# A change to a kernel

A Trainium2 kernel in Tile for eight cores. Each change is traced through the code before it is run; then its result is given, and at the end why.

## The inputs

From the reference program:

~~~python
D_MODEL = 1024
BATCH = 1
SEQ = 1024
DEPTH = 1
N_META = 16
GRID_W = 64
EPS = 1e-6
MLA_HEADS = 8
MLA_NOPE = 128
MLA_ROPE = 64
MLA_V = 128
MLA_Q_RANK = 256
MLA_KV_RANK = 256
MLA_WIDTH = MLA_HEADS * MLA_V
ROPE_BASE = 10000.0
Q_BLOCK = 128
NA_HEADS = 16
NA_HEAD_DIM = 64
NA_WIDTH = NA_HEADS * NA_HEAD_DIM
NA_WIN_R = 8
NA_WIN_C = 16
D_INNER = MLA_WIDTH + NA_WIDTH
IN_SIZES = (MLA_Q_RANK, MLA_KV_RANK, MLA_ROPE, MLA_WIDTH, NA_WIDTH, NA_WIDTH, NA_WIDTH, NA_WIDTH)
D_IN_PROJ = sum(IN_SIZES)
kernel_name = "hybrid_mla_neighbourhood_attention_encoder_layer"
_drawn_inputs = setup_float32
def setup_float32(seed: int = 0) -> dict:
    key = jax.random.key(0)
    ks = jax.random.split(key, 20)
    f32 = jnp.float32
    def nrm(k, shape, scale):
        return jax.random.normal(k, shape, f32) * scale
    def gain(k, shape):
        return 1.0 + 0.05 * jax.random.normal(k, shape, f32)
    return {
        "x": jax.random.normal(ks[0], (BATCH, SEQ, D_MODEL), f32),
        "meta_tokens": nrm(ks[1], (N_META, D_MODEL), 1.0),
        "norm_w": gain(ks[2], (DEPTH, D_MODEL)),
        "w_in": nrm(ks[3], (DEPTH, D_MODEL, D_IN_PROJ), D_MODEL ** -0.5),
        "q_lat_norm_w": gain(ks[4], (DEPTH, MLA_Q_RANK)),
        "kv_lat_norm_w": gain(ks[5], (DEPTH, MLA_KV_RANK)),
        "w_uq": nrm(ks[6], (DEPTH, MLA_Q_RANK, MLA_HEADS * (MLA_NOPE + MLA_ROPE)), MLA_Q_RANK ** -0.5),
        "w_ukv": nrm(ks[7], (DEPTH, MLA_KV_RANK, MLA_HEADS * (MLA_NOPE + MLA_V)), MLA_KV_RANK ** -0.5),
        "mla_qn_w": gain(ks[8], (DEPTH, MLA_NOPE)),
        "mla_qpe_w": gain(ks[9], (DEPTH, MLA_ROPE)),
        "mla_kn_w": gain(ks[10], (DEPTH, MLA_NOPE)),
        "mla_kpe_w": gain(ks[11], (DEPTH, MLA_ROPE)),
        "na_q_norm_w": gain(ks[12], (DEPTH, NA_HEAD_DIM)),
        "na_k_norm_w": gain(ks[13], (DEPTH, NA_HEAD_DIM)),
        "na_rel_bias": nrm(ks[14], (DEPTH, NA_HEADS, 2 * NA_WIN_R - 1, 2 * NA_WIN_C - 1), 0.5),
        "na_meta_bias": nrm(ks[15], (DEPTH, NA_HEADS, N_META), 0.5),
        "w_out": nrm(ks[16], (DEPTH, D_INNER, D_MODEL), D_INNER ** -0.5),
    }
def setup_float32(seed=0):
    import zlib
    import numpy as np
    out = dict(_drawn_inputs(seed))
    spreads = {}
    factors = {'norm_w': 7.907,
     'q_lat_norm_w': 8.0,
     'kv_lat_norm_w': 8.0,
     'mla_qn_w': 8.0,
     'mla_qpe_w': 8.0,
     'mla_kn_w': 8.0,
     'mla_kpe_w': 8.0,
     'na_q_norm_w': 8.0,
     'na_k_norm_w': 8.0,
     'na_meta_bias': 5.907}
    for name, (base, spread) in spreads.items():
        noise = np.random.default_rng([zlib.crc32(name.encode()), seed]).standard_normal(out[name].shape)
        drawn = base * np.exp(spread * noise) if base else spread * noise
        out[name] = jnp.asarray(drawn.astype(out[name].dtype))
    for name, factor in factors.items():
        out[name] = (out[name] * factor).astype(out[name].dtype)
    return out
def setup_inputs():
    return {k: jnp.asarray(v).astype(jnp.bfloat16) for k, v in setup_float32(0).items()}
~~~

## The kernel

This version passes the check below. Lines that stand in the diff are not repeated here, as marked.

~~~python
import numpy as np
import ml_dtypes
import concourse.bass as bass
from concourse import mybir
from concourse import replica_groups as RG
from contextlib import ExitStack
ALU = mybir.AluOpType
AF = mybir.ActivationFunctionType
AX = mybir.AxisListType
BF = mybir.dt.bfloat16
FH = mybir.dt.float16
F32 = mybir.dt.float32
EPS = 1e-6
ALL = [list(range(8))]
def input_shard_spec():
    C = ("core_a", "core_b", "hbm")
    return {
        "x": (None, C, None),
        "w_uq": (None, None, C),
        "w_ukv": (None, None, C),
        "na_rel_bias": (None, C, None, None),
        "na_meta_bias": (None, C, None),
    }
def _tables():
    pos = np.arange(1040, dtype=np.float64)
    inv = 10000.0 ** (-(np.arange(0, 64, 2, dtype=np.float64) / 64))
    ang = pos[:, None] * inv[None]
    cos, sin = np.cos(ang), np.sin(ang)
    rope = np.concatenate([cos, cos, -sin, sin], 1).astype(np.float32)
    ident = np.eye(128)
    anti = np.zeros((64, 192))
    for d in range(31):
        anti[d, 78 - d] = 1
        anti[32 + d, 142 - d] = 1
    c = np.arange(64)
    c0 = np.clip(c - 8, 0, 48)
    ok = (c[None, :] >= c0[:, None]) & (c[None, :] < c0[:, None] + 16)
    m = np.where(ok, 0.0, -30000.0)
    mask = np.concatenate([m, m], 0)
# ... lines 40 to 46 stand in the diff
    w_in, w_out = ins["w_in"], ins["w_out"]
    out = outs[0]
    rope_np, const_np = _tables()
    rope_d = nc.inline_tensor(rope_np, name="rope_tab")
    const_d = nc.inline_tensor(const_np, name="const_tab")
    sdma, gdma, adma = nc.sync.dma_start, nc.gpsimd.dma_start, nc.scalar.dma_start
    pid_s = nc.sync.partition_id()
    def bcast(src, n):
        return bass.AP(tensor=src.tensor, offset=src.offset, ap=[[0, 128], [1, n]])
    def row(src):
        return src.rearrange("(a b) -> a b", a=1)
    with ExitStack() as st:
        cp = st.enter_context(tc.sbuf_pool(name="const", bufs=1))
        wk = st.enter_context(tc.sbuf_pool(name="work", bufs=3))
        sp_ = st.enter_context(tc.psum_pool(name="s", bufs=4))
        tpp = st.enter_context(tc.psum_pool(name="tp", bufs=2))
        op_ = st.enter_context(tc.psum_pool(name="op", bufs=2))
        def T(shape, dt, name):
            return cp.tile(shape, dt, name=name)
        def S(shape=(128, 512)):
            return sp_.tile(list(shape), F32, name="s")
        def O(shape):
            return op_.tile(list(shape), F32, name="o")
        def TP(dt):
            return tpp.tile([128, 8, 128], dt, name="tp")
# ... lines 72 to 188 stand in the diff
            nc.vector.tensor_scalar(wq2[:, 1:2], vec[:, 6:7], vec[:, 7:8], 8.0, ALU.mult, ALU.mult)
# ... lines 190 to 268 stand in the diff
            nc.gpsimd.tensor_copy(XI[:, hh, 0:576], Xf[:, hh, 3 * 64:12 * 64])
            nc.gpsimd.tensor_copy(XI[:, hh, 576:592], mb[:, hh, :])
# ... lines 271 to 293 stand in the diff
            nc.vector.tensor_reduce(ms[0:p], jk[0:p], AX.X, ALU.add)
            r = wk.tile([128, 4], F32, name="r4")
            nc.gpsimd.tensor_tensor(r[0:p], ms[0:p], mhalf[0:p, 0:4], op=ALU.pow)
            nc.vector.tensor_tensor(dst.rearrange("p (a b) -> p a b", b=64), pb.rearrange("p (a b) -> p a b", b=64),
                                    r[0:p].unsqueeze(2).to_broadcast([p, 4, 64]), op=ALU.mult)
# ... lines 299 to 305 stand in the diff
            nc.scalar.copy(Vx[64:80, i, :, 0:64], vm_src)
        tp = TP(FH)
# ... lines 308 to 327 stand in the diff
                    nc.tensor.transpose(tp[:, i, :], qkn[:, t - 3 + i, 0:128], identh)
                    nc.tensor.transpose(tp[:, 4 + i, :], qkn[:, t - 3 + i, 128:256], identh)
                sl = slice((t - 3) * 128, (t + 1) * 128)
# ... lines 331 to 336 stand in the diff
        mq = T([128, 9, 2, 128], FH, "mq")
        qpr = T([128, 8, 64], F32, "qpr")
        def up_proj(t):
            p = 128 if t < 8 else 16
            src = every[:, t] if t < 8 else msn
            jk = jkm[t % 2]
            pb = S([128, 448])
            if t < 8:
                for b in range(2):
                    nc.tensor.matmul(pb[:, 0:192], lhsT=src[:, b, :], rhs=wuq[:, b, :], start=b == 0, stop=b == 1)
            for b in range(2):
                mm = nc.tensor.matmul(pb[0:p, 192:448], lhsT=src[:, 2 + b, 0:p], rhs=wukv[:, b, :], start=b == 0, stop=b == 1)
            if t == 0:
                for d in late2:
                    after(mm, d)
            ms = wk.tile([128, 4], F32, name="ms4")
            r = wk.tile([128, 4], F32, name="r4")
            qk = pb[:, 0:384].rearrange("p (a b) -> p a b", b=192)[:, :, 0:128]
            if t < 8:
                nc.scalar.activation(jk[:, 0:2, 0:128], qk, AF.Square)
                nc.scalar.activation(jk[:, 2, 0:64], pb[:, 128:192], AF.Square)
                nc.vector.tensor_reduce(ms[:, 0:3], jk[:], AX.X, ALU.add)
                nc.gpsimd.tensor_tensor(r[:, 0:3], ms[:, 0:3], mhalf[:, 0:3], op=ALU.pow)
                nc.vector.tensor_tensor(mq[:, t], qk, r[:, 0:2].unsqueeze(2).to_broadcast([128, 2, 128]), op=ALU.mult)
                nc.scalar.activation(qpr[:, t, :], pb[:, 128:192], AF.Copy, scale=r[:, 2:3])
            else:
                nc.scalar.activation(jk[0:p, 1, 0:128], pb[0:p, 192:320], AF.Square)
                nc.vector.tensor_reduce(ms[0:p, 1:2], jk[0:p, 1, :], AX.X, ALU.add)
                nc.gpsimd.tensor_tensor(r[0:p, 1:2], ms[0:p, 1:2], mhalf[0:p, 0:1], op=ALU.pow)
                nc.vector.tensor_scalar(mq[0:p, t, 1, :], pb[0:p, 192:320], r[0:p, 1:2], None, ALU.mult)
            nc.scalar.copy(Vm[0:p, t, 0:128], pb[0:p, 320:448])
            if t == 8:
                tp = TP(FH)
                nc.tensor.transpose(tp[:, 0, 0:16], mq[0:16, 8, 1, :], identh[0:16, 0:16])
                nc.vector.tensor_copy(knT[:, 1024:1040], tp[:, 0, 0:16])
            elif t % 4 == 3:
                rope_apply(qpe[:, t - 3:t + 1, 0:64], qpr[:, t - 3:t + 1, :], rope_q[:, t - 3:t + 1, :], 128, 4)
                sl = slice((t - 3) * 128, (t + 1) * 128)
                tp = TP(FH)
                for i in range(4):
                    nc.tensor.transpose(tp[:, i, :], mq[:, t - 3 + i, 0, :], identh)
                    nc.tensor.transpose(tp[:, 4 + i, :], mq[:, t - 3 + i, 1, :], identh)
                nc.vector.tensor_scalar(qnT[:, sl], tp[:, 0:4, :].rearrange("p a b -> p (a b)"), wq2[:, 0:1], None, ALU.mult)
                nc.scalar.copy(knT[:, sl], tp[:, 4:8, :].rearrange("p a b -> p (a b)"))
                tp = TP(FH)
                for i in range(4):
                    nc.tensor.transpose(tp[:, i, :], qpe[:, t - 3 + i, :], identh)
                nc.scalar.copy(qpT[:, sl], tp[:, 0:4, :].rearrange("p a b -> p (a b)"))
        yT = [T([128, 8, 128], BF, f"yT{i}") for i in range(2)]
        yr = [T([128, 8, 128], BF, f"yr{i}") for i in range(2)]
        cnt = {"i": 0, "e": 0}
        EDGE = {0: 7, 1: 5, 6: 3, 7: 1}
        def na_tile(t):
            edge = t in EDGE
            t0 = min(max(t - 2, 0), 4)
            lhs = qT[:, t * 128:(t + 1) * 128]
            o2 = O([128, 2, 65])
            sb2 = S([128, 2, 80])
            for hh in range(2):
                sa = S()
                nc.tensor.matmul(sa[:], lhsT=lhs, rhs=kTz[:, hh, t0 * 128:t0 * 128 + 512], start=True, stop=True)
                if not edge:
                    nc.tensor.matmul(sb2[:, hh, 0:64], lhsT=lhs, rhs=kTz[:, hh, t0 * 128 + 512:t0 * 128 + 576], start=True, stop=True)
                nc.tensor.matmul(sb2[:, hh, 64:80], lhsT=lhs, rhs=kTz[:, hh, 1024:1040], start=True, stop=True)
                sbias = wk.tile([128, 592], F32, name="sbias")
                nm = wk.tile([128, 3], F32, name="nm")
                if edge:
                    n = 528
                    b1, b2 = Xf[:, hh, EDGE[t] * 64:EDGE[t] * 64 + 512], mb[:, hh, :]
                    s2 = sb2[:, hh, 64:80]
                else:
                    n = 592
                    b1, b2 = XI[:, hh, 0:512], XI[:, hh, 512:592]
                    s2 = sb2[:, hh, :]
                nc.vector.tensor_tensor_reduce(sbias[:, 0:512], sa[:], b1, -1.0, 3.0e38, ALU.add, ALU.min, nm[:, 0:1])
                nc.vector.tensor_tensor_reduce(sbias[:, 512:n], s2, b2, -1.0, 3.0e38, ALU.add, ALU.min, nm[:, 1:2])
                nc.vector.tensor_tensor(nm[:, 2:3], nm[:, 0:1], nm[:, 1:2], op=ALU.min)
                if edge:
                    P = PNE[cnt["e"] % NP]
                    cnt["e"] += 1
                else:
                    P = PNI[cnt["i"] % NP]
                    cnt["i"] += 1
                nc.scalar.activation(P[:, 0:n], sbias[:, 0:n], AF.Exp, bias=nm[:, 2:3], scale=-1.0)
                tp = TP(BF)
                for j in range(5):
                    nc.tensor.transpose(tp[:, j, :], P[:, j * 128:(j + 1) * 128], ident)
                PT = wk.tile([128, 5, 128], BF, name="ptn")
                if hh == 0:
                    nc.vector.tensor_copy(PT[:], tp[:, 0:5, :])
                else:
                    nc.scalar.copy(PT[:], tp[:, 0:5, :])
                for j in range(5):
                    rhs = Vna[:, t0 + j, hh, :] if j < 4 else Vx[:, 4 if edge else t - 2, hh, :]
                    nc.tensor.matmul(o2[:, hh, :], lhsT=PT[:, j, :], rhs=rhs, start=j == 0, stop=j == 4)
            ri = wk.tile([128, 2], F32, name="ri")
            nc.vector.reciprocal(ri[:], o2[:, :, 64:65].rearrange("p a b -> p (a b)"))
            y = wk.tile([128, 128], BF, name="yn")
            yo = wk.tile([128, 128], F32, name="yo")
            for hh in range(2):
                nc.scalar.activation(yo[:, hh * 64:hh * 64 + 64], o2[:, hh, 0:64], AF.Copy, scale=ri[:, hh:hh + 1])
            nc.gpsimd.tensor_tensor(y[:], yo[:], gs[:, t, 128:256], op=ALU.mult)
            tp = TP(BF)
            last = nc.tensor.transpose(tp[:, 0, :], y[:], ident)
            nc.vector.tensor_copy(yT[0][:, t, :], tp[:, 0, :])
            return last
        smx = T([128, 8, 16], F32, "smx")
        nmx = T([128, 8], F32, "nmx")
        def mla_meta():
            ob = O([128, 8, 16])
            for t in range(8):
                ql = slice(t * 128, (t + 1) * 128)
                nc.tensor.matmul(ob[:, t, :], lhsT=qnT[:, ql], rhs=knT[:, 1024:1040], start=True, stop=False)
                nc.tensor.matmul(ob[:, t, :], lhsT=qpT[:, ql], rhs=msn[:, 4, :], start=False, stop=True)
            nc.scalar.copy(smx[:], ob[:])
            nc.vector.tensor_reduce(nmx[:], smx[:], AX.X, ALU.max, negate=True)
        def mla_tile(t):
            ql = slice(t * 128, (t + 1) * 128)
            sc = [S(), S()]
            for c in range(2):
                nc.tensor.matmul(sc[c][:], lhsT=qnT[:, ql], rhs=knT[:, c * 512:(c + 1) * 512], start=True, stop=False)
            for c in range(2):
                nc.tensor.matmul(sc[c][:], lhsT=qpT[:, ql], rhs=every[:, c * 4:(c + 1) * 4, 4, :], start=False, stop=True)
            nm = wk.tile([128, 3], F32, name="nm")
            for c in range(2):
                nc.vector.tensor_reduce(nm[:, c:c + 1], sc[c][:], AX.X, ALU.max, negate=True)
            nc.vector.scalar_tensor_tensor(nm[:, 2:3], nm[:, 0:1], nm[:, 1:2], nmx[:, t:t + 1], ALU.min, ALU.min)
            P = PM[t % 2]
            for c in range(2):
                nc.scalar.activation(P[:, c * 512:(c + 1) * 512], sc[c][:], AF.Exp, bias=nm[:, 2:3])
            nc.scalar.activation(P[:, 1024:1040], smx[:, t, :], AF.Exp, bias=nm[:, 2:3])
            PT = wk.tile([128, 9, 128], BF, name="ptm")
            for h in range(2):
                n = 4 + h
                tp = TP(BF)
                for j in range(n):
                    nc.tensor.transpose(tp[:, j, :], P[:, (h * 4 + j) * 128:(h * 4 + j + 1) * 128], ident)
                if h == 0:
                    nc.scalar.copy(PT[:, 0:4, :], tp[:, 0:4, :])
                else:
                    nc.vector.tensor_copy(PT[:, 4:9, :], tp[:, 0:5, :])
            o2 = O([128, 129])
            for j in range(9):
                nc.tensor.matmul(o2[:], lhsT=PT[:, j, :], rhs=Vm[:, j, :], start=j == 0, stop=j == 8)
            ri = wk.tile([128, 2], F32, name="ri")
            nc.vector.reciprocal(ri[:, 0:1], o2[:, 128:129])
            y = wk.tile([128, 128], BF, name="yn")
            yo = wk.tile([128, 128], F32, name="yo")
            nc.scalar.activation(yo[:], o2[:, 0:128], AF.Copy, scale=ri[:, 0:1])
            nc.gpsimd.tensor_tensor(y[:], yo[:], gs[:, t, 0:128], op=ALU.mult)
            tp = TP(BF)
            last = nc.tensor.transpose(tp[:, 0, :], y[:], ident)
            nc.vector.tensor_copy(yT[1][:, t, :], tp[:, 0, :])
            return last
        def a2a(i):
            with tc.collective(replica_groups=ALL, shared_outs=[yr[i][:]], sems=1) as cc:
# ... lines 493 to 508 stand in the diff
        with tc.issue_after(lastn.ins):
            pbs = [S([128, 256]) for q in range(4)]
            for q in range(4):
                for R in range(8):
                    nc.tensor.matmul(pbs[q][:], lhsT=yr[1][:, R, :], rhs=wo[:, R, q * 256:(q + 1) * 256], start=R == 0, stop=False)
        o_v = out[0].rearrange("(a p) b -> p a b", p=128)
        for q in range(4):
            pq = pbs[q][:]
            for R in range(8):
                nc.tensor.matmul(pq, lhsT=yr[0][:, R, :], rhs=wo[:, 8 + R, q * 256:(q + 1) * 256], start=False, stop=R == 7)
            nc.vector.tensor_tensor(res[q][:], pq, x_own[:, q * 256:(q + 1) * 256], op=ALU.add)
        with tc.collective(replica_groups=ALL, shared_outs=[fin], sems=4) as cc:
            for arm in tc.SwitchCoreId(engines=[mybir.EngineType.Pool], n=128):
                me = arm.logical % 8
                base = arm.logical - me
                dst = RG.logical_to_physical_core_id(base, 0)
                ad = RG.CoreAddress.from_physical(dst)
                masks = [RG.get_dma_mask_from_physical(RG.logical_to_physical_core_id(base + q, 0), dst) for q in range(8)]
                for q in range(4):
                    cc.remote_dma(finq[q][:, me, :], res[q][:], remote_sem=cc.sems[q], pid=ad.pnc, routing_id=ad.rid, dma_engine_mask=masks[me])
                if me == 0:
                    for q in range(4):
                        cc.wait_inc(cc.sems[q], sum(bin(m).count("1") for m in masks), acquire=[finq[q]])
        for q in range(4):
            sdma(out=o_v[:, :, q * 256:(q + 1) * 256], in_=finq[q])
~~~

## The check

Each version is built for the chip and then run in the instruction-level simulator with its race detector on. The run must end, and the outputs must be finite and agree with the reference within bounds. A version can fail by a data race, a semaphore race, a deadlock, NaN or inf, wrong values, a read of memory that it has not written, or a refusal by the build. The simulator fills memory that was never written with NaN and refuses most reads of bytes that still belong to an earlier tile. Tile gives a tile its slot at its first write; tiles of one tag take their slots in the order in which the code first writes them, while other ready work may be reordered; a deadlock over slots is found when the kernel is built.

## Change 1, to the kernel above

~~~diff
--- before.py
+++ after.py
@@ -40,7 +40,10 @@
     b = lambda a: np.ascontiguousarray(a).astype(ml_dtypes.bfloat16)
     anti_p = np.zeros((128, 192))
     anti_p[0:64] = anti
-    const = np.concatenate([b(ident), ident.astype(np.float16).view(ml_dtypes.bfloat16), b(mask), b(anti_p)], 1)
+    rope_m = np.zeros((128, 128), np.float32)
+    rope_m[0:16] = rope[0:16]
+    const = np.concatenate([b(ident), ident.astype(np.float16).view(ml_dtypes.bfloat16), b(mask), b(anti_p),
+                            rope_m.view(ml_dtypes.bfloat16)], 1)
     return rope, np.ascontiguousarray(const)
 def kernel(tc, ins, outs):
     nc = tc.nc
@@ -72,117 +75,151 @@
         def after(first, then):
             tc.add_manual_dep(then.ins, first.ins.name,
                               mybir.DependencyInfo(mybir.DependencyClass.Sync, mybir.DependencyReason.DATA))
+        E = mybir.EngineType
+        manual = tc.manual_schedule(engines={E.PE, E.DVE, E.Activation, E.Pool, E.SP})
+        manual.__enter__()
         x_own = T([128, 1024], BF, "x_own")
         sdma(out=x_own[:], in_=ins["x"][0])
-        const = T([128, 512], BF, "const")
+        const = T([128, 768], BF, "const")
         adma(out=const[:], in_=const_d[:])
         ident = const[:, 0:128]
         identh = const[:, 128:256].bitcast(FH)
         mask = const[:, 256:320]
         anti = const[0:64, 320:512]
+        rope_m = const[0:16, 512:768].bitcast(F32).unsqueeze(1)
         nw8 = T([8, 128], BF, "nw8")
         sdma(out=nw8[:], in_=ins["norm_w"][0].rearrange("(k p) -> k p", p=128))
+        wl = T([128, 8, 576], BF, "wl")
+        w_v = w_in[0].rearrange("(k p) c -> p k c", p=128)
+        sdma(out=wl[:, 0:4, :], in_=w_v[:, 0:4, 0:576])
+        vst = T([8, 128], BF, "vst")
         rst = T([30, 64], BF, "rst")
         nc.vector.memset(rst[:], 0.0)
         rel_v = ins["na_rel_bias"][0].rearrange("h r c -> (h r) c")
         sdma(out=rst[:, 0:31], in_=rel_v)
         sdma(out=rst[:, 32:63], in_=rel_v)
-        wl = T([128, 8, 576], BF, "wl")
-        w_v = w_in[0].rearrange("(k p) c -> p k c", p=128)
-        for k in range(0, 8, 4):
-            sdma(out=wl[:, k:k + 4, :], in_=w_v[:, k:k + 4, 0:576])
+        sdma(out=wl[:, 4:8, :], in_=w_v[:, 4:8, 0:576])
+        sdma(out=vst[0:2, :], in_=ins["q_lat_norm_w"][0].rearrange("(k p) -> k p", p=128))
+        sdma(out=vst[2:4, :], in_=ins["kv_lat_norm_w"][0].rearrange("(k p) -> k p", p=128))
         rope_own = T([128, 1, 128], F32, "rope_own")
         sdma(out=rope_own[:, 0, :], in_=rope_d[bass.ds(pid_s * 128 + 16, 128), :])
-        pew = T([128, 2, 64], BF, "pew")
-        sdma(out=pew[:, 1, :], in_=bcast(ins["mla_kpe_w"][0], 64))
-        vst = T([8, 128], BF, "vst")
-        sdma(out=vst[0:2, :], in_=ins["q_lat_norm_w"][0].rearrange("(k p) -> k p", p=128))
-        sdma(out=vst[2:4, :], in_=ins["kv_lat_norm_w"][0].rearrange("(k p) -> k p", p=128))
         xm = T([16, 1024], BF, "xm")
-        sdma(out=xm[:], in_=ins["meta_tokens"][:])
+        adma(out=xm[:], in_=ins["meta_tokens"][:])
+        mb = T([128, 2, 16], BF, "mb")
+        sdma(out=mb[:].rearrange("p a b -> p (a b)"), in_=bcast(ins["na_meta_bias"][0].rearrange("a b -> (a b)"), 32))
         wn = T([128, 8, 640], BF, "wn")
         offs = [1600, 2624, 3648, 576, 4672]
         for g in range(3):
             sdma(out=wn[:, :, g * 128:(g + 1) * 128], in_=w_v[:, :, bass.ds(pid_s * 128 + offs[g], 128)])
-        sdma(out=vst[4:5, :], in_=row(ins["mla_qn_w"][0]))
-        sdma(out=vst[5:6, :], in_=row(ins["mla_kn_w"][0]))
-        for i, nm_ in ((6, "na_q_norm_w"), (7, "na_k_norm_w")):
-            w_ = ins[nm_][0]
-            sdma(out=vst[i:i + 1, :].rearrange("a (b c) -> a b c", b=2),
-                 in_=bass.AP(tensor=w_.tensor, offset=w_.offset, ap=[[64, 1], [0, 2], [1, 64]]))
-        rope_m = T([16, 1, 128], F32, "rope_m")
-        sdma(out=rope_m[:, 0, :], in_=rope_d[0:16, :])
-        mb = T([128, 2, 16], BF, "mb")
-        sdma(out=mb[:].rearrange("p a b -> p (a b)"), in_=bcast(ins["na_meta_bias"][0].rearrange("a b -> (a b)"), 32))
-        sdma(out=pew[:, 0, :], in_=bcast(ins["mla_qpe_w"][0], 64))
         wuq = T([128, 2, 192], BF, "wuq")
         wukv = T([128, 2, 256], BF, "wukv")
         rope_q = T([128, 8, 128], F32, "rope_q")
-        late1 = [sdma(out=wuq[:], in_=ins["w_uq"][0].rearrange("(k p) c -> p k c", p=128)),
+        late0 = [sdma(out=wuq[:], in_=ins["w_uq"][0].rearrange("(k p) c -> p k c", p=128)),
                  sdma(out=wukv[:], in_=ins["w_ukv"][0].rearrange("(k p) c -> p k c", p=128))]
+        late1 = []
         for g in range(3, 5):
             late1.append(sdma(out=wn[:, :, g * 128:(g + 1) * 128], in_=w_v[:, :, bass.ds(pid_s * 128 + offs[g], 128)]))
+        late1.append(sdma(out=rope_q[:], in_=rope_d[16:1040, :].rearrange("(t p) c -> p t c", p=128)))
         wo = T([128, 16, 1024], BF, "wo")
         wo_v = w_out[0].rearrange("(k p) c -> p k c", p=128)
-        late2 = [sdma(out=rope_q[:], in_=rope_d[16:1040, :].rearrange("(t p) c -> p t c", p=128))]
+        late2 = []
         for k in (0, 4, 8, 12):
             late2.append(sdma(out=wo[:, k:k + 4, :], in_=wo_v[:, k:k + 4, :]))
+        gdma(out=vst[4:5, :], in_=row(ins["mla_qn_w"][0]))
+        gdma(out=vst[5:6, :], in_=row(ins["mla_kn_w"][0]))
+        for i, nm_ in ((6, "na_q_norm_w"), (7, "na_k_norm_w")):
+            w_ = ins[nm_][0]
+            gdma(out=vst[i:i + 1, :].rearrange("a (b c) -> a b c", b=2),
+                 in_=bass.AP(tensor=w_.tensor, offset=w_.offset, ap=[[64, 1], [0, 2], [1, 64]]))
+        pew = T([128, 2, 64], BF, "pew")
+        gdma(out=pew[:, 1, :], in_=bcast(ins["mla_kpe_w"][0], 64))
+        gdma(out=pew[:, 0, :], in_=bcast(ins["mla_qpe_w"][0], 64))
+        mhalf = T([128, 16], F32, "mhalf")
+        nc.vector.memset(mhalf[:], -0.5)
         NP = 4
         PNI = [T([128, 640], BF, f"pni{i}") for i in range(NP)]
         PNE = [T([128, 640], BF, f"pne{i}") for i in range(NP)]
         PM = [T([128, 1152], BF, f"pm{i}") for i in range(2)]
         Vm = T([128, 9, 129], BF, "Vm")
         qpe = T([128, 8, 128], FH, "qpe")
-        for i in range(NP):
-            nc.gpsimd.memset(PNI[i][:, 592:640], 0.0)
-            nc.gpsimd.memset(PNE[i][:, 528:640], 0.0)
-        for i in range(2):
-            nc.gpsimd.memset(PM[i][:, 1040:1152], 0.0)
-        nc.gpsimd.memset(Vm[:, 8, :], 0.0)
-        nc.gpsimd.memset(Vm[:, 0:8, 128:129], 2.0)
-        nc.gpsimd.memset(Vm[0:16, 8, 128:129], 2.0)
-        nc.gpsimd.memset(qpe[:], 0.0)
-        mhalf = T([128, 16], F32, "mhalf")
-        nc.vector.memset(mhalf[:], -0.5)
-        def rsq(dst, src, n, p=128):
+        rrel = T([64, 2, 16], BF, "rrel")
+        lw = T([128, 5], F32, "lw")
+        kTz = T([128, 2, 1040], FH, "kTz")
+        Vna = T([128, 8, 2, 65], BF, "Vna")
+        Vx = T([128, 5, 2, 65], BF, "Vx")
+        gs = T([128, 8, 256], F32, "gs")
+        qkn = T([128, 9, 256], FH, "qkn")
+        jkn = [T([128, 4, 65], F32, f"jkn{i}") for i in range(2)]
+        jkm = [T([128, 3, 129], F32, f"jkm{i}") for i in range(2)]
+        nc.vector.memset(rrel[:], 0.0)
+        nc.vector.memset(lw[:, 4:5], 1.0)
+        nc.vector.memset(kTz[:], 0.0)
+        nc.vector.memset(Vna[:, :, :, 64:65], 2.0)
+        nc.vector.memset(Vx[:], 0.0)
+        nc.vector.memset(Vx[64:80, 0:4, :, 64:65], 2.0)
+        nc.vector.memset(Vx[0:16, 4, :, 64:65], 2.0)
+        def late_memsets():
+            for i in range(2):
+                nc.vector.memset(jkn[i][:, :, 64:65], 64 * EPS)
+                nc.vector.memset(jkm[i][:, 0:2, 128:129], 128 * EPS)
+                nc.vector.memset(jkm[i][:, 2, 64:128], 0.0)
+                nc.vector.memset(jkm[i][:, 2, 128:129], 64 * EPS)
+            for i in range(NP):
+                nc.vector.memset(PNI[i][:, 592:640], 0.0)
+                nc.vector.memset(PNE[i][:, 528:640], 0.0)
+            for i in range(2):
+                nc.vector.memset(PM[i][:, 1040:1152], 0.0)
+            nc.vector.memset(Vm[:, 8, :], 0.0)
+            nc.vector.memset(Vm[:, 0:8, 128:129], 2.0)
+            nc.vector.memset(Vm[0:16, 8, 128:129], 2.0)
+            nc.vector.memset(qpe[:], 0.0)
+        def eps_pow(dst, src, n, p=128):
             t_ = wk.tile([128, 16], F32, name="rsq_t")
             nc.vector.tensor_scalar(t_[0:p, 0:n], src, EPS, None, ALU.add)
             nc.gpsimd.tensor_tensor(dst, t_[0:p, 0:n], mhalf[0:p, 0:n], op=ALU.pow)
-        tp = TP(BF)
-        tpv = tp[:].rearrange("p a b -> p (a b)")
-        nc.tensor.transpose(tpv[:, 0:8], nw8[:], ident[0:8, 0:8])
-        nwT = T([128, 8], F32, "nwT")
-        nc.vector.tensor_copy(nwT[:], tpv[:, 0:8])
         sndh = T([128, 8, 128], FH, "sndh")
         hT = T([128, 8, 8, 128], FH, "hT")
         hm = T([128, 8, 16], FH, "hm")
-        def hidden(src, p, dst):
+        nwT = T([128, 8], F32, "nwT")
+        vec = T([128, 8], F32, "vec")
+        def rows_to_cols(src, p, n):
+            tp = TP(BF)
+            tpv = tp[:].rearrange("p a b -> p (a b)")
+            nc.tensor.transpose(tpv[0:n, 0:p], src, ident[0:p, 0:p])
+            return tpv
+        def h_stats(src, p):
             junk = cp.tile([128, 1024], BF, name="junk", tag="junk")
-            ssq = wk.tile([128, 2], F32, name="ssq")
+            ssq = T([128, 2], F32, f"ssq{p}")
             nc.scalar.activation(junk[0:p], src, AF.Square, scale=1.0 / 32, accum_out=ssq[0:p, 0:1])
-            rsq(ssq[0:p, 1:2], ssq[0:p, 0:1], 1, p)
-            h = cp.tile([128, 1024], FH, name="h", tag=f"h{p}")
+            return ssq
+        def h_norm(src, p, ssq):
+            eps_pow(ssq[0:p, 1:2], ssq[0:p, 0:1], 1, p)
+            h = T([128, 1024], FH, f"h{p}")
             nc.vector.tensor_scalar(h[0:p], src, ssq[0:p, 1:2], None, ALU.mult)
+            return h
+        def h_transpose(h, p, dst):
             for half in range(2):
                 tp = TP(FH)
                 for k in range(4):
                     kk = half * 4 + k
                     nc.tensor.transpose(tp[:, k, 0:p], h[0:p, kk * 128:(kk + 1) * 128], identh[0:p, 0:p])
-                ev = nc.vector.tensor_tensor(dst[:, half * 4:half * 4 + 4, :], tp[:, 0:4, 0:p],
+                nc.vector.tensor_tensor(dst[:, half * 4:half * 4 + 4, :], tp[:, 0:4, 0:p],
                                         nwT[:, half * 4:half * 4 + 4].unsqueeze(2).to_broadcast([128, 4, p]), op=ALU.mult)
-            return ev
-        evh = hidden(x_own[:], 128, sndh)
-        with tc.collective(replica_groups=ALL, shared_outs=[hT[:]], sems=1) as cc:
+        ssq = h_stats(x_own[:], 128)
+        nc.vector.tensor_copy(nwT[:], rows_to_cols(nw8[:], 8, 128)[:, 0:8])
+        h_ = h_norm(x_own[:], 128, ssq)
+        h_transpose(h_, 128, sndh)
+        ssqm = h_stats(xm[:], 16)
+        snd = T([128, 5, 128], FH, "snd")
+        every = T([128, 8, 5, 128], FH, "every")
+        msn = T([128, 5, 16], FH, "msn")
+        with tc.collective(replica_groups=ALL, shared_outs=[hT[:], every[:]], sems=2) as cc:
             inc = cc.remote_dma_broadcast_einops(hT[:], sndh[:], remote_sem=cc.sems[0], repeat="R p a f -> S p R a f")
             cc.wait_inc(cc.sems[0], inc, acquire=[hT[:]])
-        with tc.issue_after(evh.ins):
-            tp = TP(BF)
-            tpv = tp[:].rearrange("p a b -> p (a b)")
-            nc.tensor.transpose(tpv[:, 0:8], vst[:], ident[0:8, 0:8])
-            vec = T([128, 8], F32, "vec")
-            nc.vector.tensor_copy(vec[:], tpv[:, 0:8])
-            lw = T([128, 5], F32, "lw")
-            nc.vector.memset(lw[:, 4:5], 1.0)
+            rv = rows_to_cols(rst[:], 30, 64)[:, 0:30].rearrange("p (h i) -> p h i", h=2)
+            nc.vector.tensor_copy(rrel[0:32, :, 0:15], rv[0:32])
+            nc.vector.tensor_copy(rrel[32:64, :, 1:16], rv[32:64])
+            nc.vector.tensor_copy(vec[:], rows_to_cols(vst[:], 8, 128)[:, 0:8])
             nc.vector.tensor_copy(lw[:, 0:4], vec[:, 0:4])
             wq2 = T([128, 2], F32, "wq2")
             nc.vector.tensor_scalar(wq2[:, 0:1], vec[:, 4:5], vec[:, 5:6], 128 * 192 ** -0.5, ALU.mult, ALU.mult)
@@ -190,79 +227,92 @@
             pewf = T([128, 2, 64], F32, "pewf")
             nc.vector.tensor_scalar(pewf[:, 0, :], pew[:, 0, :], 8 * 192 ** -0.5, None, ALU.mult)
             nc.vector.tensor_copy(pewf[:, 1, :], pew[:, 1, :])
-        def rope_w(tab, w, n):
-            p = tab.shape[0]
-            nc.gpsimd.tensor_tensor(tab[:, :, 0:64], tab[:, :, 0:64], w.unsqueeze(1).to_broadcast([p, n, 64]), op=ALU.mult)
-            nc.gpsimd.tensor_tensor(tab[:, :, 64:96], tab[:, :, 64:96],
-                                    w[:, 32:64].unsqueeze(1).to_broadcast([p, n, 32]), op=ALU.mult)
-            nc.gpsimd.tensor_tensor(tab[:, :, 96:128], tab[:, :, 96:128],
-                                    w[:, 0:32].unsqueeze(1).to_broadcast([p, n, 32]), op=ALU.mult)
-        def rope_apply(dst, src, tab, p, n):
-            t1 = cp.tile([128, n, 64], F32, name=f"rope1_{n}", tag=f"rope1_{n}")
-            t2 = cp.tile([128, n, 64], F32, name=f"rope2_{n}", tag=f"rope2_{n}")
-            nc.vector.tensor_tensor(t1[0:p], src, tab[:, :, 0:64], op=ALU.mult)
-            nc.vector.tensor_tensor(t2[0:p, :, 0:32], src[:, :, 32:64], tab[:, :, 64:96], op=ALU.mult)
-            nc.vector.tensor_tensor(t2[0:p, :, 32:64], src[:, :, 0:32], tab[:, :, 96:128], op=ALU.mult)
-            nc.vector.tensor_tensor(dst, t1[0:p], t2[0:p], op=ALU.add)
-        rope_w(rope_own[:], pewf[:, 1, :], 1)
-        tp = TP(BF)
-        tpv = tp[:].rearrange("p a b -> p (a b)")
-        nc.tensor.transpose(tpv[0:64, 0:30], rst[:], ident[0:30, 0:30])
-        rrel = T([64, 2, 16], BF, "rrel")
-        nc.vector.memset(rrel[:], 0.0)
-        rv = tpv[:, 0:30].rearrange("p (h i) -> p h i", h=2)
-        nc.vector.tensor_copy(rrel[0:32, :, 0:15], rv[0:32])
-        nc.vector.tensor_copy(rrel[32:64, :, 1:16], rv[32:64])
-        X = T([128, 32, 64], BF, "X")
-        for q in range(4):
-            pb = S([128, 16, 32])
-            for kc in range(16):
-                o = 63 - (q * 16 + kc)
-                nc.tensor.matmul(pb[:, kc, :], lhsT=anti[:, o:o + 128], rhs=rrel[:].rearrange("p a b -> p (a b)"), start=True, stop=True)
-            nc.vector.tensor_tensor(X[:, :, q * 16:(q + 1) * 16].rearrange("p a k -> p k a"), pb[:],
-                                    mask[:, q * 16:(q + 1) * 16].unsqueeze(2).to_broadcast([128, 16, 32]), op=ALU.add)
-        snd = T([128, 5, 128], FH, "snd")
-        every = T([128, 8, 5, 128], FH, "every")
-        msn = T([128, 5, 16], FH, "msn")
-        def latents(lhs, p, ropetab, dst, with_q):
-            pb = S()
-            pk = O([128, 64])
-            c0 = 0 if with_q else 256
-            for k in range(8):
-                l = lhs[:, k, :]
-                nc.tensor.matmul(pb[0:p, c0:512], lhsT=l, rhs=wl[:, k, c0:512], start=k == 0, stop=k == 7)
-                nc.tensor.matmul(pk[0:p], lhsT=l, rhs=wl[:, k, 512:576], start=k == 0, stop=k == 7)
-            ms = wk.tile([128, 3], F32, name="lat_ms")
-            tot = wk.tile([128, 3], F32, name="lat_tot")
-            jk = wk.tile([128, 256], F32, name="jk256")
-            i0 = 0 if with_q else 1
-            for i, (src, n) in enumerate([(pb[0:p, 0:256], 256), (pb[0:p, 256:512], 256), (pk[0:p], 64)]):
-                if i >= i0:
-                    sq = nc.scalar.activation(jk[0:p, 0:n], src, AF.Square, scale=n ** -0.5, accum_out=ms[0:p, i:i + 1])
-            rsq(tot[0:p, i0:3], ms[0:p, i0:3], 3 - i0, p)
-            ln = T([128, 640], FH, f"lat_n{p}")
-            nc.vector.memset(ln[0:p, 576:640], 0.0)
-            if with_q:
-                nc.vector.tensor_scalar(ln[0:p, 0:256], pb[0:p, 0:256], tot[0:p, 0:1], None, ALU.mult)
-            nc.scalar.activation(ln[0:p, 256:512], pb[0:p, 256:512], AF.Copy, scale=tot[0:p, 1:2])
-            kp = wk.tile([128, 1, 64], F32, name="kp")
-            nc.vector.tensor_scalar(kp[0:p, 0, :], pk[0:p], tot[0:p, 2:3], None, ALU.mult)
-            rope_apply(ln[0:p, 512:576].unsqueeze(1), kp[0:p], ropetab, p, 1)
-            tp = TP(FH)
-            b0 = 0 if with_q else 2
-            for i in range(b0, 5):
-                nc.tensor.transpose(tp[:, i, 0:p], ln[0:p, i * 128:(i + 1) * 128], identh[0:p, 0:p])
-            ev = nc.vector.tensor_tensor(dst[:, b0:5, :], tp[:, b0:5, 0:p], lw[:, b0:5].unsqueeze(2).to_broadcast([128, 5 - b0, p]), op=ALU.mult)
-            return sq, ev
-        sq, ev = latents(sndh, 128, rope_own[:], snd, True)
-        for d in late1:
-            after(sq, d)
-        with tc.collective(replica_groups=ALL, shared_outs=[every[:]], sems=1) as cc:
-            inc = cc.remote_dma_broadcast_einops(every[:], snd[:], remote_sem=cc.sems[0], repeat="R p a f -> S p R a f")
-            cc.wait_inc(cc.sems[0], inc, acquire=[every[:]])
-        hidden(xm[:], 16, hm)
-        rope_w(rope_m[:], pewf[0:16, 1, :], 1)
-        latents(hm, 16, rope_m[:], msn, False)
+            def rope_w(dst, tab, w, n):
+                p = tab.shape[0]
+                nc.vector.tensor_tensor(dst[:, :, 0:64], tab[:, :, 0:64], w.unsqueeze(1).to_broadcast([p, n, 64]), op=ALU.mult)
+                nc.vector.tensor_tensor(dst[:, :, 64:96], tab[:, :, 64:96],
+                                        w[:, 32:64].unsqueeze(1).to_broadcast([p, n, 32]), op=ALU.mult)
+                nc.vector.tensor_tensor(dst[:, :, 96:128], tab[:, :, 96:128],
+                                        w[:, 0:32].unsqueeze(1).to_broadcast([p, n, 32]), op=ALU.mult)
+            def rope_apply(dst, src, tab, p, n):
+                t1 = cp.tile([128, n, 64], F32, name=f"rope1_{n}", tag=f"rope1_{n}")
+                t2 = cp.tile([128, n, 64], F32, name=f"rope2_{n}", tag=f"rope2_{n}")
+                nc.vector.tensor_tensor(t1[0:p], src, tab[:, :, 0:64], op=ALU.mult)
+                nc.vector.tensor_tensor(t2[0:p, :, 0:32], src[:, :, 32:64], tab[:, :, 64:96], op=ALU.mult)
+                nc.vector.tensor_tensor(t2[0:p, :, 32:64], src[:, :, 0:32], tab[:, :, 96:128], op=ALU.mult)
+                nc.vector.tensor_tensor(dst, t1[0:p], t2[0:p], op=ALU.add)
+            rope_w(rope_own[:], rope_own[:], pewf[:, 1, :], 1)
+            rmw = T([16, 1, 128], F32, "rmw")
+            rope_w(rmw[:], rope_m, pewf[0:16, 1, :], 1)
+            def lat_mm(lhs, p, with_q):
+                pb = S()
+                pk = O([128, 64])
+                c0 = 0 if with_q else 256
+                for k in range(8):
+                    nc.tensor.matmul(pb[0:p, c0:512], lhsT=lhs[:, k, :], rhs=wl[:, k, c0:512], start=k == 0, stop=k == 7)
+                    nc.tensor.matmul(pk[0:p], lhsT=lhs[:, k, :], rhs=wl[:, k, 512:576], start=k == 0, stop=k == 7)
+                return pb, pk
+            def lat_stats(pb, pk, p, with_q):
+                ms = T([128, 3], F32, f"lat_ms{p}")
+                tot = T([128, 3], F32, f"lat_tot{p}")
+                jk = wk.tile([128, 256], F32, name="jk256")
+                i0 = 0 if with_q else 1
+                for i, (src, n) in enumerate([(pb[0:p, 0:256], 256), (pb[0:p, 256:512], 256), (pk[0:p], 64)]):
+                    if i >= i0:
+                        sq = nc.scalar.activation(jk[0:p, 0:n], src, AF.Square, scale=n ** -0.5, accum_out=ms[0:p, i:i + 1])
+                eps_pow(tot[0:p, i0:3], ms[0:p, i0:3], 3 - i0, p)
+                return tot, sq
+            def lat_norm(pb, pk, tot, p, ropetab, with_q):
+                ln = T([128, 640], FH, f"lat_n{p}")
+                nc.vector.memset(ln[0:p, 576:640], 0.0)
+                nc.scalar.activation(ln[0:p, 256:512], pb[0:p, 256:512], AF.Copy, scale=tot[0:p, 1:2])
+                kp = T([128, 1, 64], F32, f"kp{p}")
+                nc.vector.tensor_scalar(kp[0:p, 0, :], pk[0:p], tot[0:p, 2:3], None, ALU.mult)
+                if with_q:
+                    nc.vector.tensor_scalar(ln[0:p, 0:256], pb[0:p, 0:256], tot[0:p, 0:1], None, ALU.mult)
+                rope_apply(ln[0:p, 512:576].unsqueeze(1), kp[0:p], ropetab, p, 1)
+                return ln
+            def lat_tr(ln, p, dst, with_q):
+                tp = TP(FH)
+                b0 = 0 if with_q else 2
+                for i in range(b0, 5):
+                    nc.tensor.transpose(tp[:, i, 0:p], ln[0:p, i * 128:(i + 1) * 128], identh[0:p, 0:p])
+                return nc.vector.tensor_tensor(dst[:, b0:5, :], tp[:, b0:5, 0:p],
+                                               lw[:, b0:5].unsqueeze(2).to_broadcast([128, 5 - b0, p]), op=ALU.mult)
+            X = T([128, 32, 64], BF, "X")
+            def toep_mm(q):
+                pb = S([128, 16, 32])
+                for kc in range(16):
+                    o = 63 - (q * 16 + kc)
+                    nc.tensor.matmul(pb[:, kc, :], lhsT=anti[:, o:o + 128], rhs=rrel[:].rearrange("p a b -> p (a b)"), start=True, stop=True)
+                return pb
+            def toep_ev(q, pb):
+                nc.vector.tensor_tensor(X[:, :, q * 16:(q + 1) * 16].rearrange("p a k -> p k a"), pb[:],
+                                        mask[:, q * 16:(q + 1) * 16].unsqueeze(2).to_broadcast([128, 16, 32]), op=ALU.add)
+            pb, pk = lat_mm(sndh, 128, True)
+            late_memsets()
+            hm_ = h_norm(xm[:], 16, ssqm)
+            tpb = [toep_mm(0), toep_mm(1)]
+            tot, sq = lat_stats(pb, pk, 128, True)
+            for d in late0:
+                after(sq, d)
+            toep_ev(0, tpb[0])
+            ln = lat_norm(pb, pk, tot, 128, rope_own[:], True)
+            toep_ev(1, tpb[1])
+            h_transpose(hm_, 16, hm)
+            ev = lat_tr(ln, 128, snd, True)
+            for d in late1:
+                after(ev, d)
+            inc = cc.remote_dma_broadcast_einops(every[:], snd[:], remote_sem=cc.sems[1], repeat="R p a f -> S p R a f")
+            cc.wait_inc(cc.sems[1], inc, acquire=[every[:]])
+        tpb = [toep_mm(2), toep_mm(3)]
+        toep_ev(2, tpb[0])
+        toep_ev(3, tpb[1])
+        pb, pk = lat_mm(hm, 16, False)
+        tot, sq = lat_stats(pb, pk, 16, False)
+        ln = lat_norm(pb, pk, tot, 16, rmw[:], False)
+        lat_tr(ln, 16, msn, False)
+        manual.__exit__(None, None, None)
         Xf = X[:].rearrange("p (h i) k -> p h (i k)", h=2)
         XI = T([128, 2, 592], BF, "XI")
         for hh in range(2):
@@ -271,23 +321,6 @@
             nc.gpsimd.memset(XI[0:64, hh, 512:576], -30000.0)
             nc.gpsimd.memset(XI[64:128, hh, 0:64], -30000.0)
         qT = T([128, 1024], FH, "qT")
-        kTz = T([128, 2, 1040], FH, "kTz")
-        nc.vector.memset(kTz[:], 0.0)
-        Vna = T([128, 8, 2, 65], BF, "Vna")
-        nc.vector.memset(Vna[:, :, :, 64:65], 2.0)
-        Vx = T([128, 5, 2, 65], BF, "Vx")
-        nc.vector.memset(Vx[:], 0.0)
-        nc.vector.memset(Vx[64:80, 0:4, :, 64:65], 2.0)
-        nc.vector.memset(Vx[0:16, 4, :, 64:65], 2.0)
-        gs = T([128, 8, 256], F32, "gs")
-        qkn = T([128, 9, 256], FH, "qkn")
-        jkn = [T([128, 4, 65], F32, f"jkn{i}") for i in range(2)]
-        jkm = [T([128, 3, 129], F32, f"jkm{i}") for i in range(2)]
-        for i in range(2):
-            nc.vector.memset(jkn[i][:, :, 64:65], 64 * EPS)
-            nc.vector.memset(jkm[i][:, 0:2, 128:129], 128 * EPS)
-            nc.vector.memset(jkm[i][:, 2, 64:128], 0.0)
-            nc.vector.memset(jkm[i][:, 2, 128:129], 64 * EPS)
         def qk_norm(pb, p, jk, dst):
             nc.scalar.activation(jk[0:p, :, 0:64], pb.rearrange("p (a b) -> p a b", b=64), AF.Square)
             ms = wk.tile([128, 4], F32, name="ms4")
@@ -299,7 +332,7 @@
         pb = S()
         for k in range(8):
             nc.tensor.matmul(pb[0:16, 0:384], lhsT=hm[:, k, :], rhs=wn[:, k, 0:384], start=k == 0, stop=k == 7)
-        qk_norm(pb[0:16, 0:256], 16, jkn[0], qkn[0:16, 8, :])
+        qk_norm(pb[0:16, 0:256], 16, jkn[1], qkn[0:16, 8, :])
         vm_src = pb[0:16, 256:384].rearrange("p (h d) -> p h d", h=2)
         nc.scalar.copy(Vx[0:16, 4, :, 0:64], vm_src)
         for i in range(4):
@@ -308,20 +341,14 @@
         nc.tensor.transpose(tp[:, 0, 0:16], qkn[0:16, 8, 128:256], identh[0:16, 0:16])
         nc.vector.tensor_copy(kTz[0:64, 0, 1024:1040], tp[0:64, 0, 0:16])
         nc.vector.tensor_copy(kTz[64:128, 1, 1024:1040], tp[64:128, 0, 0:16])
-        def in_proj(t):
+        def in_qkv(t):
             pb = S()
-            pg = O([128, 256])
             for k in range(8):
-                lhs = hT[:, t, k, :]
-                nc.tensor.matmul(pb[:, 0:384], lhsT=lhs, rhs=wn[:, k, 0:384], start=k == 0, stop=k == 7)
-                nc.tensor.matmul(pg[:], lhsT=lhs, rhs=wn[:, k, 384:640], start=k == 0, stop=k == 7)
+                nc.tensor.matmul(pb[:, 0:384], lhsT=hT[:, t, k, :], rhs=wn[:, k, 0:384], start=k == 0, stop=k == 7)
             qk_norm(pb[:, 0:256], 128, jkn[t % 2], qkn[:, t, :])
             nc.scalar.copy(Vna[:, t, :, 0:64], pb[:, 256:384].rearrange("p (h d) -> p h d", h=2))
             if t >= 4:
                 nc.gpsimd.tensor_copy(Vx[0:64, t - 4, :, :], Vna[0:64, t, :, :])
-            th = wk.tile([128, 256], F32, name="th")
-            nc.scalar.activation(th[:], pg[:], AF.Tanh, scale=0.5)
-            nc.vector.scalar_tensor_tensor(gs[:, t, :], th[:], 1.0, pg[:], ALU.add, ALU.mult)
             if t % 4 == 3:
                 tp = TP(FH)
                 for i in range(4):
@@ -331,6 +358,13 @@
                 nc.vector.tensor_scalar(qT[:, sl], tp[:, 0:4, :].rearrange("p a b -> p (a b)"), wq2[:, 1:2], None, ALU.mult)
                 nc.vector.tensor_copy(kTz[0:64, 0, sl], tp[0:64, 4:8, :].rearrange("p a b -> p (a b)"))
                 nc.scalar.copy(kTz[64:128, 1, sl], tp[64:128, 4:8, :].rearrange("p a b -> p (a b)"))
+        def in_g(t):
+            pg = O([128, 256])
+            for k in range(8):
+                nc.tensor.matmul(pg[:], lhsT=hT[:, t, k, :], rhs=wn[:, k, 384:640], start=k == 0, stop=k == 7)
+            th = wk.tile([128, 256], F32, name="th")
+            nc.scalar.activation(th[:], pg[:], AF.Tanh, scale=0.5)
+            return nc.vector.scalar_tensor_tensor(gs[:, t, :], th[:], 1.0, pg[:], ALU.add, ALU.mult)
         qnT = T([128, 1024], FH, "qnT")
         qpT = T([128, 1024], FH, "qpT")
         knT = T([128, 1040], FH, "knT")
@@ -493,16 +527,22 @@
                 inc = cc.remote_dma_broadcast_einops(yr[i][:], yT[i][:], remote_sem=cc.sems[0], rearrange="R p S f -> S p R f")
                 cc.wait_inc(cc.sems[0], inc, acquire=[yr[i][:]])
         for t in range(4):
-            in_proj(t)
-        rope_w(rope_q[:], pewf[:, 0, :], 8)
+            in_qkv(t)
+        for t in range(4):
+            in_g(t)
+        rope_w(rope_q[:], rope_q[:], pewf[:, 0, :], 8)
         for t in [8] + list(range(8)):
             up_proj(t)
         mla_meta()
-        order = "M0 I4 N0 M1 I5 N1 M2 I6 M3 I7 N2 M4 N3 M5 N4 M6 N5 M7 A1 N6 N7 A0".split()
+        order = "M0 I4 N0 G4 M1 I5 N1 G5 M2 I6 G6 M3 I7 G7 N2 M4 N3 M5 N4 M6 N5 M7 A1 N6 N7 A0".split()
         for o in order:
-            last = {"M": mla_tile, "I": in_proj, "N": na_tile, "A": a2a}[o[0]](int(o[1]))
+            last = {"M": mla_tile, "I": in_qkv, "G": in_g, "N": na_tile, "A": a2a}[o[0]](int(o[1]))
             if o == "N7":
                 lastn = last
+            if o == "G5":
+                with tc.issue_after(last.ins):
+                    for i in range(2):
+                        nc.vector.memset(yr[i][:, 0, 0:2], 0.0)
         res = [T([128, 256], BF, f"res{c}") for c in range(4)]
         fin = hT[:].rearrange("p r k f -> p r (k f)").bitcast(BF)
         finq = [fin[:, :, q * 256:(q + 1) * 256] for q in range(4)]
~~~

### Trace

1. Hunks in order.
- `_tables`: `const` gains 256 bf16 columns holding `rope_m`, 16 real rows of fp32.
- Setup: `manual_schedule` over five engines. The DMA order changes and some loads move to the Pool or ACT queue. `late0/late1/late2` are regrouped and memsets move to DVE. `hidden` and `latents` split into helpers, and `ssq`, `lat_ms`, `lat_tot`, `kp` become const tiles. One collective with `sems=2` covers `hT` and `every`.
- Next: the Toeplitz work is interleaved, `rmw` is new, and `manual.__exit__` comes after `lat_tr(ln, 16, msn, False)`.
- Then the moved `kTz`, `Vna`, `Vx`, `gs`, `qkn`, `jkn`, `jkm` blocks are removed, and the meta norm uses `jkn[1]`.
- `in_proj` splits into `in_qkv` and `in_g`.
- Last: a new `order`, and memsets of two elements of each `yr`.

2. Table shapes. 128 + 128 + 64 + 192 = 512 old columns, plus 128 fp32 seen as 256 bf16, gives 768, matching `T([128, 768], BF, "const")`. `const[0:16, 512:768].bitcast(F32).unsqueeze(1)` is [16,1,128], starting at byte 1024, a multiple of 4. `rope_w(rmw[:], rope_m, ...)` writes all 128 columns of `rmw` (0:64, 64:96, 96:128) before `lat_norm` reads it. Both inputs start at partition 0.

3. Could the low halves of the fp32 cosines be a NaN? Read as bf16, a low half with its exponent bits all set is an inf or NaN pattern, and some of about 960 distinct values probably have it. The only access under the bf16 name is the DMA copy, equal dtypes on both sides, so bytes pass unchanged. The one arithmetic read is the F32 view, whose values are finite. No printed line does arithmetic on the halves. Whether a plain copy is inspected is not shown, so this stays a residual risk.

4. SP queue under manual order: `x_own`, `nw8`, half of `wl`, `rst`, the other half, `vst` rows 0 to 3, `rope_own`, `mb`, `wn` groups 0 to 2, `late0`, `late1`, `late2`. `rst` waits for `nc.vector.memset(rst[:], 0.0)`, the first DVE instruction, so SP is not stuck there. `late0` waits for `sq`, the last Square of the 128-row latents. Does `sq` need anything behind it in SP? `late1` waits for `ev`, which needs `vst`, `rope_own` and `pew`; `pew` and the rest of `vst` are on Pool. No cycle.

5. `late2` now holds only the four `wo` loads, waiting for `mm` in `up_proj(0)`, outside the manual region. That matmul needs `wukv` (`late0`) and `every`. `rope_q` moved into `late1`, so it does not wait for `mm`; its first use, `rope_w(rope_q[:], rope_q[:], ...)`, follows. No SP instruction behind `late2` feeds `mm`. The later SP work is the output store. A wait onto a later-traced instruction is how the former `after` calls worked too, yet the decisive fact here is the absence of a cycle in the listed queues.

6. Initial writes. `vst`: rows 0:2, 2:4 on SP; 4, 5, 6, 7 on Pool; eight rows before `rows_to_cols(vst[:], 8, 128)`. `rst`: memset, then 0:31 and 32:63. `rrel` is cleared before the two partial copies. `lw[:, 4:5]` is memset and 0:4 copied. `jkn[1]` has column 64 set by `late_memsets`, and its 0:64 by the Square on rows 0:16, which are the rows reduced. `msn[:, 0:2]` stays unwritten, but reads use `2 + b` and 4 only. `qpe`, `Vm`, P tails: cleared on DVE in `late_memsets` over the same ranges as the removed Pool memsets.

7. TP slots (2): `nw8` takes slot 0, the first half of `h_` slot 1, the second half slot 0 after the `nwT` copy. Then `rst`, `vst`, two halves of `hm_`, `lat_tr`, finally the 16-row `lat_tr`. On DVE each evacuation comes in the same order as its transposes on PE: `nwT`, the two `sndh` products, `rrel`, `vec`, the `hm` products, `snd`. Thus each third tile waits only for an earlier DVE instruction.

8. S slots (4): latent `pb`, `tpb[0]`, `tpb[1]`, then `toep_mm(2)` as fourth and `toep_mm(3)` as fifth. The fifth needs a slot freed by an earlier tile; the readers of latent `pb` are the ACT copy and the DVE product in `lat_norm`. These need `tot`, from Pool, and nothing from the fifth tile. The 16-row `pb` is sixth and needs another freed slot; `tpb[0]` of the first pair is read by `toep_ev(0)`. O has `pk` twice, 64 fp32 each, in two slots. Closed by DVE order: `toep_ev(0)`, `lat_norm`, `toep_ev(1)` all precede the later pair.

9. Pool queue: gdmas, pow for x, first broadcast, `wait_inc(cc.sems[0], ...)`, pow for xm, pow for the latents, second broadcast, second wait. If the first wait holds Pool, can the cores block each other? Every core issues its `hT` broadcast before that wait, from `sndh`, which depends only on local loads. So each `sems[0]` fills, and the pows follow. The second send needs `snd`, whose chain needs only those pows. `sems[0]` and `sems[1]` are separate, so neither count can satisfy the other wait. How the collective's entry is scheduled inside a manual region is not shown.

10. Remote destinations: both `hT` and `every` are in `shared_outs` and neither is written locally before. Readers follow `acquire=[hT[:]]` and `acquire=[every[:]]`. `snd` is complete (`dst[:, 0:5, :]`) before it is sent.

11. Scalar pointers and pow. `eps_pow` writes `t_` on DVE, Pool reads it, and DVE then reads the result; these are different engines on tracked tiles. The two `junk` tiles share one slot with ACT writers only. `ms` is written column by column, and with `with_q` false columns 1 and 2 only, the range read as `i0:3`.

12. GpSimd operands: `ssq`, `t_`, `mhalf`, `tot` are SBUF, as the Trainium skill's PSUM page requires by denying GpSimd any PSUM access. Transposes write BF or FH tiles at unit step, in runs of 8, 30, 128 or 16, all even.

13. Split projection. `in_g(0..3)` comes before M0 to M3 and N0 to N3 read `gs`; G4 to G7 precede M4 and N4. `I7` writes `qT`/`kTz` for tiles 4 to 7 before N2, whose `t0 = 0` extra block is columns 512:576. N0 and N1 are edges on tiles 0 to 3. Each of `pb` and `pg` has its own bank and group, k = 0 start, k = 7 stop.

14. `yr` memset: could a peer's data arrive before it? `a2a(i)` names `yr[i]` in `shared_outs` and comes after the memset in the code, so the memset is a tracked earlier write to the shared tile. Peers send after readiness, and the two zeros are overwritten by block R = 0. `issue_after(last.ins)` puts DVE memsets behind a DVE instruction that has no dependence on `yr`, so no cycle.

15. Space: `const` grows 512 B and the old `rope_m` tile goes; `rmw` adds 512 B; three `kp` buffers of 256 B become two. Growth is negligible.

16. Ranking: no certain fault followed from the lines. The riskiest access is the remote write of `every` under the shared collective, closed by `shared_outs=[hT[:], every[:]], sems=2` and its own wait. Manual ordering with deadlock, and the bf16 bit patterns, remain as residual risks. The forecast is a pass.

Verdict before the run: it passes the check (chance of passing: 72 in 100).

### Result

The version produced NaN or inf.

~~~text
concourse.bass_interp.WorkerFailure: Worker process crashed during simulation: 1 (exit code 1), 3 (exit code 1), 4 (exit code 1), 6 (exit code 1), 7 (exit code 1), 8 (exit code 1)
Worker 1 raised bass_rust.NonfiniteError: const_tab has 174 nan elements, 0.177001953125%
(The other workers' errors are in this exception's `raised`, and on stderr.)
~~~

## Trying a fix

Step 3 names this fault. `const_tab` holds 128 × 768 = 98,304 bf16 elements, and 174 of them are 0.177001953125%. Many are cosines just below one, whose fp32 low half is 0xFFxx. A finite table needs `rope_m` kept as fp32; `rope_d` already holds its rows.

~~~diff
--- before.py
+++ after.py
@@ -41,8 +41,5 @@
     anti_p = np.zeros((128, 192))
     anti_p[0:64] = anti
-    rope_m = np.zeros((128, 128), np.float32)
-    rope_m[0:16] = rope[0:16]
-    const = np.concatenate([b(ident), ident.astype(np.float16).view(ml_dtypes.bfloat16), b(mask), b(anti_p),
-                            rope_m.view(ml_dtypes.bfloat16)], 1)
+    const = np.concatenate([b(ident), ident.astype(np.float16).view(ml_dtypes.bfloat16), b(mask), b(anti_p)], 1)
     return rope, np.ascontiguousarray(const)
 def kernel(tc, ins, outs):
@@ -81,5 +78,5 @@
         x_own = T([128, 1024], BF, "x_own")
         sdma(out=x_own[:], in_=ins["x"][0])
-        const = T([128, 768], BF, "const")
+        const = T([128, 512], BF, "const")
         adma(out=const[:], in_=const_d[:])
         ident = const[:, 0:128]
@@ -87,5 +84,6 @@
         mask = const[:, 256:320]
         anti = const[0:64, 320:512]
-        rope_m = const[0:16, 512:768].bitcast(F32).unsqueeze(1)
+        rope_m = T([16, 1, 128], F32, "rope_m")
+        adma(out=rope_m[:, 0, :], in_=rope_d[0:16, :])
         nw8 = T([8, 128], BF, "nw8")
         sdma(out=nw8[:], in_=ins["norm_w"][0].rearrange("(k p) -> k p", p=128))
@@ -244,5 +242,5 @@
             rope_w(rope_own[:], rope_own[:], pewf[:, 1, :], 1)
             rmw = T([16, 1, 128], F32, "rmw")
-            rope_w(rmw[:], rope_m, pewf[0:16, 1, :], 1)
+            rope_w(rmw[:], rope_m[:], pewf[0:16, 1, :], 1)
             def lat_mm(lhs, p, with_q):
                 pb = S()
~~~

`const_tab` returns to 512 columns of real bf16 and fp16 values, and the meta rows come from the finite fp32 `rope_tab`. The load waits for nothing, stands on the ACT queue before `xm`, and fills all of `rope_m` before `rope_w` reads it. The 512 bytes given back by `const` pay for the new tile. The first run stopped at the table, so a deadlock or race under `manual_schedule` or the shared collective may still show. Chance of passing: 80 in 100.

The patched version passed the check.

The pass confirms that no other fault of the change stops this check; the patched version was not run on a chip. The patch makes the table finite: no fp32 bits remain in a bf16 table. The kernel computes with the same rotary values as before, so the patch quiets the check and mends no wrong value on a chip. It gives up the packing of the meta rows into `const`, and issues one more load. "A finite table needs `rope_m` kept as fp32" holds while the DMA reads the table through a bf16 view; declaring the whole packed table fp32 is another place to mend.

## Why change 1 failed

The deciding rule: the elements that a plain DMA copy reads from its source must be finite in the dtype of the view through which it reads them. `adma(out=const[:], in_=const_d[:])` reads the table with no bitcast, so as bf16. Before the change `const_np` held only values written as bf16 or fp16, and the rotary rows reached the kernel through `rope_tab`, which is fp32. The patched version returns to that separation.

In the failing version the only fp32 arithmetic on the packed bytes goes through `.bitcast(F32)`, and the Trainium skill's DMA page calls the default operation a memory copy. On a chip the values would be right, and only the checker objects.

The trace in hindsight. Step 3 asked the right question and left it open as a residual risk. It said some low halves "probably" hold a NaN pattern, then argued "The only access under the bf16 name is the DMA copy, equal dtypes on both sides, so bytes pass unchanged". That sentence is true of the bytes, but it does not settle whether values are inspected where no arithmetic reads them. The stated check fails on NaN or inf without that limit, and `const_d[:]`, the view that the DMA reads, is bf16, with no bitcast.

The step also hedged where one value would have decided it. Position 1 with the smallest frequency has an angle near 1.3e-4, so its cosine rounds to 1; by position 15 the angle is near 2.0e-3 and the word is 0x3F7FFFDE, whose low half 0xFFDE is a NaN. Step 16 then ranked the danger as residual.

Step 9 lists the first `wait_inc` as a Pool queue entry that might hold Pool. By default it executes nothing and holds no engine; later accesses to the acquired buffer wait.

Step 8 lists the readers of the latent `pb` as those in `lat_norm` only. The Squares of `lat_stats` read it too, on ACT and before the copy, so its conclusion that these readers need nothing from the fifth tile stands.

To carry over. When a table packs data of a wider type under a narrower declared dtype, check for NaN and inf in the dtype of each view through which a plain DMA copy reads it; unchanged bytes and a correctly typed later read do not excuse an earlier plain DMA copy through a view in which an element is NaN or inf.
